# A change to a kernel

A Trainium2 kernel in raw Bass. Each change is traced through the code before it is run; then its result is given, and at the end why.

## The inputs

From the reference program:

~~~python
D_MODEL = 1024
BATCH = 1
SEQ = 256
DEPTH = 1
HEAD_DIM = 64
D_MIX = D_MODEL
N_HEADS_A = (D_MIX // 2) // HEAD_DIM
N_KV_A = 2
N_HEADS_B = (D_MIX // 2) // HEAD_DIM
DILATED_CONFIGS = ((128, 1), (512, 4), (2048, 16))
Q_BLOCK = 128
GRID_W = 64
ROPE_THETA = 10000.0
D_FF = 2816
EPS = 1e-6
NEG_INF = -1e30
A_Q = N_HEADS_A * HEAD_DIM
A_KV = N_KV_A * HEAD_DIM
B_QKV = N_HEADS_B * HEAD_DIM
QKV_COLS = A_Q + 2 * A_KV + 3 * B_QKV
QKV_SPLITS = (A_Q, A_Q + A_KV, A_Q + 2 * A_KV, A_Q + 2 * A_KV + B_QKV, A_Q + 2 * A_KV + 2 * B_QKV)
DEPTH_2 = 2
RG_WIDTH = 512
RG_HEADS = 8
RG_HEAD_DIM = RG_WIDTH // RG_HEADS
RG_CONV = 4
RG_C = 8.0
SB_HEADS = 8
SB_HEAD_DIM = 64
SB_WIDTH = SB_HEADS * SB_HEAD_DIM
SB_QBLOCK = 128
AB_IN = 2 * RG_WIDTH + 3 * SB_WIDTH
AB_MIX = RG_WIDTH + SB_WIDTH
S5_WIDTH = 512
S5_GROUP = 16
S5_GROUPS = S5_WIDTH // S5_GROUP
S5_STATE = 64
MOBA_HEADS = 4
MOBA_HEAD_DIM = 128
MOBA_WIDTH = MOBA_HEADS * MOBA_HEAD_DIM
MOBA_BLOCK = 256
MOBA_TOPK = 3
def setup_inputs(seed=0):
    out = dict(first_inputs(seed))
    for name, value in second_inputs(seed + 1).items():
        if name != "x":
            out[name + "_2"] = value
    return out
def setup_inputs(seed=0):
    import zlib
    import numpy as np
    out = dict(_drawn_inputs(seed))
    spreads = {}
    factors = {'ffn1_post_g': 3.761,
     'mix_post_g': 3.157,
     'q_norm_g': 5.809,
     'k_norm_g': 5.641,
     'ffn2_pre_g': 5.547,
     'ffn2_post_g': 7.597,
     'ab_norm_2': 8.0,
     'ab_conv_b_2': 4.82,
     'ab_gate_a_b_2': 29.134,
     'ab_gate_x_b_2': 24.065,
     'cd_norm_2': 124.736,
     'cd_lam_re_2': 64.0,
     'cd_lam_im_2': 37.76,
     'cd_log_dt_2': 45.064,
     'cd_b_re_2': 53.344,
     'cd_b_im_2': 51.032,
     'cd_c_re_2': 54.144,
     'cd_c_im_2': 52.552,
     'cd_glu_b_2': 200.0,
     'ffn_norm_2': 21.382,
     'final_norm_2': 192.588}
    for name, (base, spread) in spreads.items():
        noise = np.random.default_rng([zlib.crc32(name.encode()), seed]).standard_normal(out[name].shape)
        drawn = base * np.exp(spread * noise) if base else spread * noise
        out[name] = __import__('jax').numpy.asarray(drawn.astype(out[name].dtype))
    for name, factor in factors.items():
        out[name] = (out[name] * factor).astype(out[name].dtype)
    return out
~~~

## The kernel

This version passes the check below. Parts that the changes do not touch are left out, as marked.

~~~python
from contextlib import ExitStack
import math
import numpy as np
import concourse.bass as bass
from concourse import mybir
F32 = mybir.dt.float32
F32R = mybir.dt.float32r
ACT = mybir.ActivationFunctionType
ALU = mybir.AluOpType
AX = mybir.AxisListType
P = 128
SEQ = 256
TT = SEQ // P
D = 1024
KC = D // P
FF = 2816
FCH = FF // P
HD = 64
EPS = 1e-6
NEG = -1e30
# ... lines 21 to 37 left out
COL_GLUB = COL_DSKIP + 4
COL_LR = COL_GLUB + 4
COL_LI = COL_LR + S5_TILES
COL_LDT = COL_LI + S5_TILES
COL_SEL = COL_LDT + S5_TILES
COL_HALFPI = COL_SEL + 2
COL_EPS = COL_HALFPI + 1
# ... lines 45 to 50 stand in the diff
    for k, m in STREAM:
        if (k, m) == (kind, n):
            return at
        at += FCH if k == "ffn" else MIX_IN[m] + MIX_OUT
    return at
FFN_ITEM = [part_base("ffn", n) for n in range(4)]
MIX_ITEM = [part_base("mix", n) for n in range(3)]
N_ITEMS = FFN_ITEM[3] + FCH
UNITS = [sum(MIX_IN[:m]) + MIX_OUT * m for m in range(4)]
class Step:
    def __init__(self, sem):
        self.sem, self.count = sem, 0
    def mark(self, instruction):
        self.count += 1
        instruction.then_inc(self.sem, 1)
    def done(self, engine):
        engine.wait_ge(self.sem, self.count)
def build(nc, a):
    with ExitStack() as ctx:
# ... lines 70 to 74 left out
        hT = [sb("hT_" + part, [P, KC, SEQ], F32R) for part in ("high", "low")]
# ... lines 76 to 93 left out
        chw = sb("chw", [P, 8, SEQ])[:, :, :]
        scratch = sb("scratch", [P, TABLES + 2 * S5_TILES * SEQ])
        ps = ctx.enter_context(nc.psum_tensor("ps", [P, 8 * 512], F32))
        def bank(i, n=1):
            return ps[:, i * 512:(i + n) * 512]
        at, limit = [0], [TABLES + 2 * S5_TILES * SEQ]
        def take(n):
            at[0] += n
            assert at[0] <= limit[0], at[0]
            return scratch[:, at[0] - n:at[0]]
# ... lines 104 to 113 left out
        rope_b = take(2 * TT * 4 * HD).rearrange("p (k t h d) -> p k t h d", k=2, t=TT, h=4)
        qT = [take(4 * SEQ).rearrange("p (c s) -> p c s", s=SEQ) for _ in range(2)]
        kTA = take(SEQ)
        kTB = take(4 * SEQ).rearrange("p (c s) -> p c s", s=SEQ)
        vA = take(TT * P).rearrange("p (t n) -> p t n", t=TT)
        vB = take(TT * 512).rearrange("p (t n) -> p t n", t=TT)
        raw = take(2 * 512).rearrange("p (r n) -> p r n", r=2)
        xn1 = take(512)
        t1 = take(512)
        t2 = take(512)
        rop = take(2 * 512).rearrange("p (r n) -> p r n", r=2)
        pT = [take(2 * 512).rearrange("p (r n) -> p r n", r=2)]
        at[0] = 0
        probs = [take(3 * 512).rearrange("p (r n) -> p r n", r=3)]
# ... lines 128 to 134 stand in the diff
        kS = take(4 * SEQ).rearrange("p (c s) -> p c s", c=4)
        vS = take(TT * 512).rearrange("p (t n) -> p t n", t=TT)
        after = at[0]
        xr = take(4 * (SEQ + 3)).rearrange("p (c s) -> p c s", c=4)
        xc = take(4 * SEQ).rearrange("p (c s) -> p c s", c=4)
        gg = ffn_s
        rgate = take(4 * SEQ).rearrange("p (c s) -> p c s", c=4)
# ... lines 142 to 149 stand in the diff
        uT = take(4 * SEQ).rearrange("p (c s) -> p c s", c=4)
        qM = take(4 * SEQ).rearrange("p (c s) -> p c s", c=4)
        kM = take(4 * SEQ).rearrange("p (c s) -> p c s", c=4)
        vM = take(TT * 512).rearrange("p (t n) -> p t n", t=TT)
        yT = take(4 * SEQ).rearrange("p (c s) -> p c s", c=4)
        after = at[0]
        pc, pw = (chw[:, k:k + 4, :].rearrange("p (r h) s -> p r h s", r=2) for k in (0, 4))
        zz, dC, dS = (take(2 * 512).rearrange("p (r h s) -> p r h s", r=2, h=2) for _ in range(3))
        at[0] = after
        probs.append(take(3 * 512).rearrange("p (r n) -> p r n", r=3))
        pT.append(take(2 * 512).rearrange("p (r n) -> p r n", r=2))
        ssc.append(take(2 * 512).rearrange("p (r n) -> p r n", r=2))
# ... lines 162 to 167 left out
        s5s = {n: small[:, 80 + 16 * k:96 + 16 * k] for k, n in enumerate(["dt", "mag", "th", "k", "t"])}
        def col(k, n=1):
            return cols[:, k:k + n]
        s = {n: sem(n) for n in [
            "x_loaded0", "x_loaded1", "early_loaded", "s5c_loaded", "late_loaded", "ab_loaded", "cd_loaded",
# ... lines 173 to 176 left out
            "ffn_tt0", "mix_tt0",
            "psq_done", "pstd_ready", "gained", "x_ready", "final_ready",
            "proj_done", "proj_free", "raw_ready", "qkvar_ready", "qkstd_ready", "xn_ready", "t2_ready",
            "rop_ready", "ropT_psum", "ropT_evac",
# ... lines 181 to 187 stand in the diff
            "dve_step", "act_step", "pool_step"]}
        gu_loaded = [s["gu_loaded0"], s["gu_loaded1"]]
        dn_loaded = [s["dn_loaded0"], s["dn_loaded1"]]
        def loaded(item):
# ... lines 192 to 197 left out
        def wait_used(engine, g):
            for f in range(4):
                if FFN_ITEM[f] <= g < FFN_ITEM[f] + FCH:
                    engine.wait_ge(s["up_ready"], FCH * f + g - FFN_ITEM[f] + 1)
            for m in range(3):
                if MIX_ITEM[m] <= g < MIX_ITEM[m] + MIX_IN[m] + MIX_OUT:
                    engine.wait_ge(s["proj_done"], UNITS[m] + g - MIX_ITEM[m] + 1)
        def wait_out(engine, p, t):
            if t == 0:
                engine.wait_ge(s["mix_tt0" if p % 2 else "ffn_tt0"], p // 2 + 1)
            elif p % 2 == 0:
                engine.wait_ge(s["down_done"], FCH * (p // 2 + 1))
            else:
                engine.wait_ge(s["proj_done"], UNITS[p // 2 + 1])
        def wait_unit(engine, m, j):
            if m == 0 and j < 7:
                engine.wait_ge(s["raw_ready"], j + 1)
            else:
                engine.wait_ge(s["proj_free"], (j - 6, j + 3, j + 13)[m])
        def rope_heads(r):
            return 2 if r == 2 else 4
        def rope_dst(r):
            if r == 2:
                return kTA.unsqueeze(1)
            dst, u = {0: (qT[0], 0), 1: (qT[0], 1), 3: (qT[1], 0), 4: (qT[1], 1), 5: (kTB, 0),
# ... lines 223 to 232 left out
        for pair in range(8):
            for e in range(2):
                half = slice(64 * e, 64 * e + 64)
# ... lines 236 to 253 left out
        def _(sp_):
# ... lines 255 to 292 left out
        def _(pe):
# ... lines 294 to 334 left out
            def ffn(f, n):
                base, G0 = FFN_ITEM[f], FCH * f
                gate_up(0, base % 2, base, G0, first=n)
                gate_up(1, 1 - base % 2, base + 1, G0 + 1)
                down(0, G0, start=True)
                with pe.Fori(1, FCH // 2) as r:
                    for h in range(2):
                        gate_up(h, (base + h) % 2, r * 2 + (base + h), r * 2 + (G0 + h))
                        down(1 - h, r * 2 + (G0 + h - 1))
                down(1, G0 + FCH - 1, stop=True)
            def project(m, v, n, feature):
                item = MIX_ITEM[m] + v
                sl = item % 2
                pe.wait_ge(s["gu_split"], item + 1)
                if v >= 4:
                    wait_unit(pe, m, v - 4)
                out = bank(v % 4)
                for h in range(2):
                    for k in range(KC):
                        if v == 0 and h == 0:
                            wait_hT(n, k)
                        for pw_, px in PASSES:
                            wk = gu[pw_][:, sl, k * SEQ:(k + 1) * SEQ]
                            cut_ = slice(h * P, (h + 1) * P)
                            lhsT, rhs = ((wk[:, cut_], hT[px][:, k, :]) if feature
                                         else (hT[px][:, k, cut_], wk))
                            i = nc.tensor.matmul(out[:, h * SEQ:(h + 1) * SEQ], lhsT, rhs,
                                                 start=(pw_, px, k) == (0, 0, 0),
                                                 stop=(pw_, px, k) == (1, 0, KC - 1))
                i.then_inc(s["proj_done"], 1)
# ... lines 365 to 440 left out
            ffn(1, 2)
            transposes(3)
            for v in range(4):
                project(1, v, 3, True)
            pe.wait_ge(s["conv_done"], 4)
            pe.wait_ge(s["ab_loaded"], 48)
            for w in range(2):
                for c in range(4):
# ... lines 449 to 496 stand in the diff
            ffn(2, 4)
            transposes(5)
            project(2, 0, 5, True)
            project(2, 1, 5, True)
            wait_unit(pe, 2, 1)
            pe.wait_ge(s["bb_ready"], 4)
# ... lines 503 to 545 left out
        def _(act):
            step = Step(s["act_step"])
            for name, dst in (("ident", ident[:, :]), ("cols", cols[:, :])):
                act.dma_start(dst, a[name]).then_inc(s["early_loaded"], 16)
            def first_constants():
# ... lines 551 to 554 left out
                for name, dst in (("biasB", biasB[:, :, :]), ("axial", axial[:, :, :, :]),
                                  ("qkg", qkg[:, :, :]), ("rope_b", rope_b[:, :, :, :, :])):
                    act.dma_start(dst, a[name]).then_inc(s["late_loaded"], 16)
            def first_exps():
                act.wait_ge(s["s5c_loaded"], 16)
                step.mark(nc.scalar.activation(lam["e"], col(COL_LAM, 4), ACT.Abs))
                nc.scalar.activation(s5s["dt"], col(COL_LDT, S5_TILES), ACT.Exp).then_inc(s["exp_dt"], 1)
                nc.scalar.activation(s5c[:, 2, :], s5c[:, 2, :], ACT.Exp).then_inc(s["exp_dt"], 1)
                step.done(act)
                nc.scalar.activation(lam["e"], lam["e"], ACT.Exp, scale=-1.0).then_inc(s["lam_e"], 1)
# ... lines 565 to 570 left out
            def dn_high_first(f):
                act.wait_ge(dn_loaded[0], loaded(FCH * f))
                nc.scalar.activation(dn[0][:, 0, :], dn_raw[:, 0, :], ACT.Copy).then_inc(s["dn_high"], 1)
# ... lines 574 to 576 left out
            def norm(n):
                for t in range(TT):
                    for half in range(2):
                        if n > 0:
                            act.wait_ge(s["x_ready"], 4 * (n - 1) + 2 * t + half + 1)
# ... lines 582 to 592 left out
                    nc.scalar.activation(st["std"][:, t:t + 1], st["ss"][:, k:k + 1], ACT.Sqrt,
                                         scale=1.0 / D, bias=st["mean0"][:, t:t + 1]) \
# ... lines 595 to 601 left out
            def ffn(f, side={}):
                base, G0 = FFN_ITEM[f], FCH * f
                def step_of(i, r=None):
                    plain, arrived = during(i, r)
                    h, static = i % 2, r is None
                    act.wait_ge(s["gate_ready"], plain(G0 + 1))
                    if not static or G0 + i >= 2:
                        act.wait_ge(s["prod_done"], plain(G0 - 1))
                    nc.scalar.activation(sil_s[:, h, :], bank(4 + h)[:, 0:SEQ], ACT.Silu) \
                      .then_inc(s["silu_ready"], 1)
                    if not static or i < FCH - 1:
                        act.wait_ge(dn_loaded[1 - h], arrived(G0 + 1))
                        if not static or G0 + i > 0:
                            act.wait_ge(s["down_done"], plain(G0))
                        nc.scalar.activation(dn[0][:, 1 - h, :], dn_raw[:, 1 - h, :], ACT.Copy) \
                          .then_inc(s["dn_high"], 1)
                    sl = (base + i) % 2
                    if not static or base + i + 2 < N_ITEMS:
                        act.wait_ge(gu_loaded[sl], arrived(base + 2))
                        act.wait_ge(s["up_ready"], plain(G0 + 1))
                        nc.scalar.activation(gu[0][:, sl, :], gu_raw[:, sl, :], ACT.Copy) \
                          .then_inc(s["gu_high"], 1)
                step_of(0)
                step_of(1)
                first = 2
                for i in range(2, FCH, 2):
                    if i < FCH - 2 and not (side.keys() & {i, i + 1}):
                        continue
                    if i > first:
                        with act.Fori(first // 2, i // 2) as r:
                            for h in range(2):
                                step_of(h, r)
                    for k in (i, i + 1):
                        step_of(k)
                        if k in side:
                            side[k]()
                    first = i + 2
            def evacuate(m, v, dst, func=ACT.Copy):
                gu_high(MIX_ITEM[m] + v + 2)
                act.wait_ge(s["proj_done"], UNITS[m] + v + 1)
                src = bank(v % 4).rearrange("p (h s) -> p h s", h=2)
                nc.scalar.activation(dst, src, func).then_inc(s["proj_free"], 1)
# ... lines 644 to 650 left out
            def post(p):
                c = 1.0 if p % 2 else 4.0
                warm_sqrt()
                for t in range(TT):
                    wait_out(act, p, t)
                    for half in range(2):
# ... lines 657 to 662 left out
                        if half == 0:
                            step.mark(nc.scalar.activation(
                                st["pmean0"][:, t:t + 1], st["pss"][:, k:k + 1], ACT.Identity,
                                scale=c / D, bias=col(COL_EPS + (p % 2 == 0))))
                    step.done(act)
                    nc.scalar.activation(st["pstd"][:, t:t + 1], st["pss"][:, k:k + 1], ACT.Sqrt,
                                         scale=c / D, bias=st["pmean0"][:, t:t + 1]) \
                      .then_inc(s["pstd_ready"], 1)
            def attention(heads):
                first, last = heads[0]["a"], heads[-1]["a"]
                for e in range(first, last + 4):
# ... lines 674 to 685 left out
                    if first <= g <= last:
# ... lines 687 to 690 left out
                        nc.scalar.activation(h["pT"], bank(3 + g % 2), ACT.Copy).then_inc(s["pt_ready"], 1)
                    g = e - 3
                    if first <= g <= last and heads[g - first]["heads_out"] is not None:
                        act.wait_ge(s["v_done"], g + 1)
                        src, c = heads[g - first]["heads_out"]
                        nc.scalar.activation(hT[0][:, c, :], src, ACT.Copy).then_inc(s["o_high"], 1)
# ... lines 697 to 714 left out
            for v in range(9):
                if v < 7:
# ... lines 717 to 724 left out
                    nc.scalar.activation(raw[:, v % 2, 0:TT * w].rearrange("p (t n) -> p t n", t=TT),
                                         src[:, :, 0:w], ACT.Copy).then_inc(s["raw_ready"], 1)
# ... lines 727 to 731 left out
                else:
                    evacuate(0, v, vB[:, :, (v - 7) * SEQ:(v - 6) * SEQ])
                if 0 <= v - 1 < 7:
                    rope_in_out(v - 1)
            attention(heads1)
# ... lines 737 to 743 stand in the diff
            def trig_tables(jb, half):
                tS, tC = tabS[:, 4 * jb:4 * jb + 4, :], tabC[:, 4 * jb:4 * jb + 4, :]
                if half == 0:
                    act.wait_ge(s["angles"], jb + 1)
                    step.mark(nc.scalar.activation(tC, tS, ACT.Abs))
                    step.done(act)
                    nc.scalar.activation(tC, tC, ACT.Sin, bias=col(COL_HALFPI), scale=-1.0) \
# ... lines 751 to 780 stand in the diff
                step.mark(nc.scalar.activation(rga[:, c, :], rgate[:, c, :], ACT.Exp,
                                               scale=lam["neg8"][:, c:c + 1]))
            step.done(act)
# ... lines 784 to 826 stand in the diff
            act.dma_start(cc[:, 0:2, :, :], a["cc"]).then_inc(s["cd_loaded"], 16)
            act.dma_start(glu, a["glu"]).then_inc(s["cd_loaded"], 16)
            norm_out(4)
            next_splits(2)
            ffn(2)
# ... lines 832 to 834 left out
            for v in range(8):
                u = v % 2
                dst = ((uT, qM, kM)[v // 2][:, 2 * u:2 * u + 2, :] if v < 6
# ... lines 838 to 841 left out
            for c in range(4):
                act.wait_ge(s["y_sum"], c + 1)
                nc.scalar.activation(yT[:, c, :], yT[:, c, :], ACT.Gelu_apprx_tanh).then_inc(s["y_gelu"], 1)
            for c in range(4):
                act.wait_ge(s["glu_psum"], c + 1)
                nc.scalar.activation(uT[:, c, :], bank(4 + c)[:, 0:SEQ], ACT.Sigmoid,
                                     bias=col(COL_GLUB + c)).then_inc(s["glu_sig"], 1)
            for c in range(4):
                act.wait_ge(s["s5_y"], c + 1)
                nc.scalar.activation(hT[0][:, c, :], yT[:, c, :], ACT.Copy).then_inc(s["s5_high"], 1)
# ... lines 852 to 861 left out
        def _(dve):
            step = Step(s["dve_step"])
            def gu_low(g):
                dve.wait_ge(s["gu_high"], g + 1)
                nc.vector.tensor_tensor(gu[1][:, g % 2, :], gu_raw[:, g % 2, :], gu[0][:, g % 2, :],
                                        ALU.subtract).then_inc(s["gu_split"], 1)
# ... lines 868 to 870 left out
            def next_splits(f):
                if f:
                    gu_low(FFN_ITEM[f] + 1)
                dve.wait_ge(s["dn_high"], FCH * f + 1)
                nc.vector.tensor_tensor(dn[1][:, 0, :], dn_raw[:, 0, :], dn[0][:, 0, :], ALU.subtract) \
                  .then_inc(s["dn_split"], 1)
            def low_of(c, src, name, value, done):
                dve.wait_ge(s[name], value)
                nc.vector.tensor_tensor(hT[1][:, c, :], src, hT[0][:, c, :], ALU.subtract) \
                  .then_inc(s[done], 1)
# ... lines 881 to 906 left out
            def ffn(f, side={}):
                base, G0 = FFN_ITEM[f], FCH * f
                def step_of(i, r=None):
                    plain, arrived = during(i, r)
                    h, static = i % 2, r is None
                    dve.wait_ge(s["silu_ready"], plain(G0 + 1))
                    dve.wait_ge(s["up_ready"], plain(G0 + 1))
                    if not static or G0 + i >= 2:
                        dve.wait_ge(s["act_ready"], plain(G0 - 1))
                    nc.vector.tensor_tensor(prod_s[:, h, :], sil_s[:, h, :], bank(6 + h)[:, 0:SEQ],
                                            ALU.mult).then_inc(s["prod_done"], 1)
                    dve.wait_ge(s["prod_done"], plain(G0 + 1))
                    if not static or G0 + i >= 2:
                        dve.wait_ge(s["down_done"], plain(G0 - 1))
                    nc.vector.tensor_copy(act_s[0][:, h, :], prod_s[:, h, :]).then_inc(s["act_high"], 1)
                    dve.wait_ge(s["act_high"], plain(G0 + 1))
                    nc.vector.tensor_tensor(act_s[1][:, h, :], prod_s[:, h, :], act_s[0][:, h, :],
                                            ALU.subtract).then_inc(s["act_ready"], 1)
                    if not static or i < FCH - 1:
                        dve.wait_ge(s["dn_high"], plain(G0 + 2))
                        nc.vector.tensor_tensor(dn[1][:, 1 - h, :], dn_raw[:, 1 - h, :],
                                                dn[0][:, 1 - h, :], ALU.subtract) \
                          .then_inc(s["dn_split"], 1)
                    sl = (base + i) % 2
                    if not static or base + i + 2 < N_ITEMS:
                        dve.wait_ge(s["gu_high"], plain(base + 3))
                        nc.vector.tensor_tensor(gu[1][:, sl, :], gu_raw[:, sl, :], gu[0][:, sl, :],
                                                ALU.subtract).then_inc(s["gu_split"], 1)
                step_of(0)
                step_of(1)
                first = 2
                for i in range(2, FCH, 2):
                    if i < FCH - 2 and not (side.keys() & {i, i + 1}):
                        continue
                    if i > first:
                        with dve.Fori(first // 2, i // 2) as r:
                            for h in range(2):
                                step_of(h, r)
                    for k in (i, i + 1):
                        step_of(k)
                        if k in side:
                            side[k]()
                    first = i + 2
            def post_normed(p):
# ... lines 951 to 960 left out
                for t in range(TT):
# ... lines 962 to 966 left out
                    for half in range(2):
                        hs = halves[half]
                        nc.vector.scalar_tensor_tensor(x[:, t, hs], postw[:, t, hs], rinv, x[:, t, hs],
                                                       ALU.mult, ALU.add).then_inc(s["x_ready"], 1)
# ... lines 971 to 973 left out
            def post_plain(p):
                for t in range(TT):
                    wait_out(dve, p, t)
                    for half in range(2):
                        hs = slice(half * 512, (half + 1) * 512)
                        nc.vector.tensor_tensor(x[:, t, hs], x[:, t, hs], bank(2 * t + half), ALU.add) \
                          .then_inc(s["x_ready"], 1)
# ... lines 981 to 984 left out
            def attention(heads):
                first, last = heads[0]["a"], heads[-1]["a"]
                for e in range(first, last + 4):
                    if e == first and heads[0]["bias"] is not None:
                        dve.wait_ge(s["biasM_loaded"], 16)
                    if e <= last:
# ... lines 991 to 998 left out
                            nc.vector.tensor_scalar(stat[:, n_, 0:2], stat[:, n_, 0:2], -h["scale"], None,
                                                    ALU.mult).then_inc(s["max_ready"], 1)
                        else:
                            if e >= first + 2 and heads[e - first - 2]["bias"] is not None:
                                dve.wait_ge(s["p_ready"], e - 1)
                            for t in range(TT):
                                step.mark(nc.vector.tensor_tensor_reduce(
                                    out=h["exp_in"][:, t * SEQ:(t + 1) * SEQ],
                                    in0=scores[:, t * SEQ:(t + 1) * SEQ], in1=h["bias"][:, t, :],
                                    scale=h["scale"], scalar=-3e38, op0=ALU.add, op1=ALU.max,
# ... lines 1009 to 1023 left out
                    if first <= g <= last and heads[g - first]["heads_out"] is not None:
                        src, c = heads[g - first]["heads_out"]
                        done = c + 1 if first == 0 else 8 + c - 3
# ... lines 1027 to 1050 left out
            dve.wait_ge(s["s5_arg"], 1)
            nc.vector.reciprocal(s5c[:, 2, :], chw[:, 4, :]).then_inc(s["s5_rden"], 1)
            def flat(tab):
                return tab.rearrange("p t h d -> p (t h d)")
            for r in range(7):
# ... lines 1056 to 1062 left out
                if r < 3:
# ... lines 1064 to 1069 left out
                    nc.vector.tensor_scalar(qk["var"][:, 0:nh], qk["ss"][:, 0:nh], 1.0 / HD, EPS,
                                            ALU.mult, ALU.add).then_inc(s["qkvar_ready"], 1)
# ... lines 1072 to 1101 left out
            dve.wait_ge(s["zeroed"], 1)
            for c in range(4):
                step.mark(nc.vector.tensor_scalar(xc[:, c, :], xr[:, c, 0:SEQ], col(COL_CONV + c),
                                                  col(COL_CONVB + c), ALU.mult, ALU.add))
            for tap in range(1, 4):
                step.done(dve)
                for c in range(4):
                    i = nc.vector.scalar_tensor_tensor(xc[:, c, :], xr[:, c, tap:tap + SEQ],
                                                       col(COL_CONV + 4 * tap + c), xc[:, c, :],
                                                       ALU.mult, ALU.add)
                    if tap < 3:
# ... lines 1113 to 1119 stand in the diff
            step.mark(nc.vector.tensor_tensor(asq, rga[:, :, :], rga[:, :, :], ALU.mult))
            step.done(dve)
            step.mark(nc.vector.scalar_tensor_tensor(rgate[:, :, :], asq, 1.0, rgate[:, :, :],
                                                     ALU.add, ALU.mult))
# ... lines 1124 to 1131 stand in the diff
            step.done(dve)
# ... lines 1133 to 1173 stand in the diff
            next_splits(2)
            ffn(2)
            post_plain(4)
            norm_low(5)
            dve.wait_ge(s["trig"], 8)
            def both(tab, j):
                return tab[:, j, :].unsqueeze(1).broadcast_to([P, 2, SEQ])
            def s5_modulate(j):
# ... lines 1182 to 1184 left out
                bu = bank(4 + j % 2).rearrange("p (h s) -> p h s", h=2)
# ... lines 1186 to 1226 left out
        def _(pool):
# ... lines 1228 to 1253 left out
            nc.gpsimd.tensor_tensor(A[4], A[4], A[5], ALU.add).then_inc(s["s5_arg"], 1)
# ... lines 1255 to 1257 left out
            pool.wait_ge(s["x_ready"], 4)
# ... lines 1259 to 1279 left out
            pool.wait_ge(s["x_ready"], 8)
# ... lines 1281 to 1292 left out
            tt(lam["acc"], lam["acc"], lam["pos"], ALU.add)
# ... lines 1294 to 1297 left out
            for jb in range(4):
                g = slice(4 * jb, 4 * jb + 4)
                for j in range(4 * jb, 4 * jb + 4):
                    step.mark(nc.gpsimd.tensor_scalar(tabS[:, j, :], trow[:, :], s5s["th"][:, j:j + 1],
                                                      None, ALU.mult))
                step.done(pool)
                ang, k, t = tabS[:, g, :], tabC[:, g, :], chw[:, 4:8, :]
# ... lines 1305 to 1312 stand in the diff
            tt(cs, mag, cs, ALU.mult)
            ts(cs, cs, 1.0, None, ALU.subtract, ALU.bypass)
            tt(sn, mag, sn, ALU.mult)
            tt(A[4], cs, lr, ALU.mult)
            tt(A[5], sn, li, ALU.mult)
            tt(A[4], A[4], A[5], ALU.add)
            tt(A[5], sn, lr, ALU.mult)
            tt(A[6], cs, li, ALU.mult)
            tt(A[5], A[5], A[6], ALU.subtract)
# ... lines 1322 to 1325 left out
            tt(A[0], A[0], A[1], ALU.subtract)
            tt(A[1], A[4], bi, ALU.mult)
            tt(A[2], A[5], br, ALU.mult)
            tt(A[1], A[1], A[2], ALU.add)
            for part in range(2):
                for g in range(2):
# ... lines 1332 to 1356 stand in the diff
            tt_(cc[:, 1, :, :], cc[:, 1, :, :], -1.0, None, ALU.mult).then_inc(s["cc_ready"], 1)
            def s5_sum(j):
                pool.wait_ge(s["s5_mod"], 2 * (j + 1))
                r = j % 2
                nc.gpsimd.tensor_tensor(pc[:, r, 0, :], pc[:, r, 0, :], pw[:, r, 1, :], ALU.add) \
                  .then_inc(s["zin_ready"], 1)
                nc.gpsimd.tensor_tensor(pc[:, r, 1, :], pc[:, r, 1, :], pw[:, r, 0, :], ALU.subtract) \
# ... lines 1364 to 1375 left out
def kernel(**inputs):
# ... lines 1377 to 1382 left out
    def ffn_gu(gate, up):
        return np.stack([by_rows(m).reshape(P, KC, FCH, P) for m in (gate, up)], axis=1) \
                 .transpose(3, 0, 1, 2, 4).reshape(FCH, P, GU)
    def mix_gu(blocks):
        wide = np.concatenate(blocks, axis=1)
        return by_rows(wide).reshape(P, KC, -1, SEQ).transpose(2, 0, 1, 3).reshape(-1, P, GU)
    pairs = [c + 4 * e for c in range(4) for e in range(2)]
    qkv, wo = w["w_qkv"][0], w["w_out"][0]
    qa = qkv[:, :512].reshape(D, 8, HD)[:, pairs].reshape(D, 512)
    wo = np.concatenate([wo[:512].reshape(8, HD, D)[pairs].reshape(512, D), wo[512:]])
    ab, cd = w["ab_w_in_2"][0], w["cd_w_in_2"][0]
    wgu = np.concatenate([
# ... lines 1395 to 1401 stand in the diff
    wdn = np.concatenate([w[n][i] for n, i in (("ffn1_w_down", 0), ("ffn2_w_down", 0),
                                               ("ffn_w_down_2", 0), ("ffn_w_down_2", 1))])
    wdn = wdn.reshape(4 * FCH, P, D)
    def column(v):
# ... lines 1406 to 1408 left out
    ldt_n = np.broadcast_to(ldt[:, None], (G, N))
# ... lines 1410 to 1420 left out
        return np.repeat(v.reshape(4, 8, N).transpose(1, 0, 2), PG, axis=0).reshape(P, 4 * N)
# ... lines 1422 to 1433 left out
    gbd = np.zeros((2, HD, 2, 4, 2, HD), f32)
    for e in range(2):
        gbd[e, :, :, :, e, :] = gates[:, :, e].transpose(2, 0, 1, 3)
    gbd = gbd.reshape(P, 2, 4, P)
# ... lines 1438 to 1450 left out
    rope_b = np.stack(rope_tables([angles(t, HD)]), axis=1)
    rope_b = np.repeat(rope_b[:, :, :, None, :], 4, axis=3)
    s5in = np.concatenate([s5c.reshape(P, 5 * SEQ), np.broadcast_to(t.astype(f32), (P, SEQ))], axis=1)
    diff = t[None, :] - t[:, None]
    count = (np.abs(diff) <= 64).astype(f32)
# ... lines 1456 to 1458 left out
    biasB = np.where(count > 0, np.log(np.maximum(count, 1)) * HD ** 0.5, NEG).astype(f32)
    biasB = biasB.reshape(TT, P, SEQ).transpose(1, 0, 2)
    slopes = 2.0 ** (-8.0 * np.arange(1, 5) / 4)
    biasM = np.where(diff <= 0, slopes[:, None, None] * diff * P ** 0.5, NEG).astype(f32)
    biasM = biasM.reshape(4, TT, P, SEQ).transpose(2, 0, 1, 3)
# ... lines 1464 to 1476 stand in the diff
    arrays, args = {}, {}
    for name, v in data.items():
        arrays["in_" + name] = np.ascontiguousarray(v)
        args[name] = nc.dram_tensor("in_" + name, v.shape, F32, kind="ExternalInput").ap()
# ... lines 1481 to 1484 left out
~~~

## The check

Each version is built for the chip and then run in the instruction-level simulator with its race detector on. The run must end, and the outputs must be finite and agree with the reference within bounds. A version can fail by a data race, a semaphore race, a deadlock, NaN or inf, wrong values, a read of memory that it has not written, or a refusal by the build. The simulator fills memory that was never written with NaN and refuses most reads of bytes that still belong to an earlier tile. The race detector takes semaphore waits and drains, with what follows from them, as order. Queue order serves between TensorE's matmuls and transposes, except in the row-tile case below; on another engine it does not order a compute instruction's write after an earlier compute instruction's read, whatever the distance. It also counts as data races, when nothing orders them, two engines on one PSUM bank and 32-partition quadrant, reads included; two matmuls from different row tiles of one tiling mode into one bank and quadrant; and two Pool instructions in which different Q7 cores both read or both write the same 16 partitions, the cores being counted from each operand's start partition. A wait on an engine's compute instruction covers its earlier compute instructions. Most reads of SBUF or PSUM bytes last written under another tensor's name are refused, padding included.

## Change 1, to the kernel above

~~~diff
--- before.py
+++ after.py
@@ -45,6 +45,8 @@
 N_COLS = COL_EPS + 2
 MIX_IN = (9, 10, 8)
 MIX_OUT = 4
+STICK_BANK = (4, 6, 0, 2)
+STICK_OUT = (4, 6, 5, 7)
 STREAM = [("ffn", 0), ("mix", 0), ("ffn", 1), ("mix", 1), ("ffn", 2), ("mix", 2), ("ffn", 3)]
 def part_base(kind, n):
     at = 0
@@ -128,7 +130,7 @@
         ssc = [raw]
         at[0], limit[0] = TABLES - 2048, TABLES
         tri = take(2 * P).rearrange("p (k m) -> p k m", k=2)
-        masks = take(2 * 384).rearrange("p (k m) -> p k m", k=2)
+        mask = take(384)
         gbd = take(2 * 4 * P).rearrange("p (w c m) -> p w c m", w=2, c=4)
         at[0], limit[0] = 0, TABLES - 2048
         qS = take(4 * SEQ).rearrange("p (c s) -> p c s", c=4)
@@ -142,8 +144,10 @@
         igate = take(4 * SEQ).rearrange("p (c s) -> p c s", c=4)
         rga = take(4 * SEQ).rearrange("p (c s) -> p c s", c=4)
         at[0] = after
-        zs, lg, sp = (take(2 * 768).rearrange("p (r h s) -> p r h s", r=2, h=2) for _ in range(3))
-        wz = chw[:, 0:6, :].rearrange("p a b -> p (a b)").rearrange("p (r h s) -> p r h s", r=2, h=2)
+        zs = take(4 * 768).rearrange("p (b h s) -> p b h s", b=4, h=2)
+        lg = [take(768).rearrange("p (h s) -> p h s", h=2) for _ in range(2)]
+        lg += [chw[:, 3 * k:3 * k + 3, :].rearrange("p a b -> p (a b)").rearrange("p (h s) -> p h s", h=2)
+               for k in range(2)]
         glu = scratch[:, TABLES - 2048:TABLES].rearrange("p (k m) -> p k m", k=4)
         biasM = chw.rearrange("p (m t) k -> p m t k", m=4)
         at[0] = 0
@@ -181,7 +185,7 @@
             "s_ready", "max_ready", "p_ready", "pn_ready", "pt_psum", "pt_ready", "v_done", "o_high", "o_ready",
             "tables_ready", "exp_dt", "lam_e", "lam_den", "lam_rden", "lam_s", "s5_arg", "s5_trig", "s5_rden", "angles", "trig",
             "zeroed", "conv_done", "gates_done", "rg_act", "rg_q", "rg_sqrt", "rg_ix", "rg_y", "rg_high", "rg_done",
-            "z_psum", "z_evac", "z_abs", "z_log", "sp_raw", "sp_ready", "zm_ready", "r_psum", "t_ready",
+            "z_psum", "z_evac", "z_log", "sp_ready", "r_psum", "t_ready",
             "w_ready", "sbo_psum", "sbo_high", "sbo_done",
             "bb_ready", "cc_ready", "bu_done", "s5_mod", "zin_ready", "s5_scan", "s5_dem", "y_done", "y_sum",
             "y_gelu", "glu_psum", "glu_sig", "s5_y", "s5_high", "s5_done",
@@ -449,48 +453,46 @@
                     i = nc.tensor.matmul(bank(4 + 2 * w, 2)[:, c * SEQ:(c + 1) * SEQ], gbd[:, w, c, :],
                                          xc[:, c, :], start=True, stop=True)
             i.then_inc(s["gates_done"], 1)
-            for v in range(4, 10):
-                project(1, v, 3, v // 2 != 3)
-            pe.wait_ge(s["rg_done"], 4)
-            wait_unit(pe, 1, 9)
+            for v in range(4, 9):
+                project(1, v, 3, v < 8)
             def stick_scores(b):
-                if b >= 2:
-                    pe.wait_ge(s["z_evac"], b - 1)
                 for e in range(2):
                     r0 = slice(64 * e, 64 * e + 64)
-                    z = bank(2 * (b % 2) + e)
+                    z = bank(STICK_BANK[b] + e)
                     nc.tensor.matmul(z[:, 0:SEQ], kS[r0, b, 0:P], qS[r0, b, :], start=True, stop=True)
                     i = nc.tensor.matmul(z[:, SEQ:384], kS[r0, b, P:SEQ], qS[r0, b, P:SEQ],
                                          start=True, stop=True)
                 i.then_inc(s["z_psum"], 1)
             def stick_sums(b):
                 pe.wait_ge(s["sp_ready"], b + 1)
-                if b >= 1:
-                    pe.wait_ge(s["t_ready"], b)
                 for e in range(2):
-                    R = bank(4 + e)
-                    w = sp[:, b % 2, e, :]
+                    R = bank(STICK_BANK[b] + e)
+                    w = lg[b][:, e, :]
                     nc.tensor.matmul(R[:, 0:SEQ], tri[:, 0, :], w[:, 0:SEQ], start=True, stop=False)
                     nc.tensor.matmul(R[:, P:SEQ], tri[:, 1, :], w[:, SEQ:384], start=False, stop=True)
                     i = nc.tensor.matmul(R[:, SEQ:384], tri[:, 0, :], w[:, SEQ:384], start=True, stop=True)
                 i.then_inc(s["r_psum"], 1)
             def stick_values(b):
                 pe.wait_ge(s["w_ready"], b + 1)
-                if b >= 2:
-                    pe.wait_ge(s["sbo_done"], b - 1)
                 for e in range(2):
-                    o = bank(6 + b % 2)[64 * e:64 * e + 64, :]
-                    w = wz[:, b % 2, e, :]
+                    o = bank(STICK_OUT[b])[64 * e:64 * e + 64, :]
+                    w = zs[:, b, e, :]
                     v = vS[:, :, (2 * b + e) * HD:(2 * b + e + 1) * HD]
                     nc.tensor.matmul(o[:, 0:SEQ], v[:, 0, :], w[:, 0:SEQ], start=True, stop=False)
                     i = nc.tensor.matmul(o[:, P:SEQ], v[:, 1, :], w[:, SEQ:384], start=False, stop=True)
                 i.then_inc(s["sbo_psum"], 1)
+            pe.wait_ge(s["rg_act"], 4)
+            wait_unit(pe, 1, 7)
             stick_scores(0)
+            project(1, 9, 3, False)
             stick_scores(1)
+            wait_unit(pe, 1, 9)
+            stick_scores(2)
+            stick_scores(3)
+            stick_sums(0)
             for b in range(4):
-                stick_sums(b)
-                if b + 2 < 4:
-                    stick_scores(b + 2)
+                if b + 1 < 4:
+                    stick_sums(b + 1)
                 stick_values(b)
             project_out(1, lambda k: ("rg_done", k + 1) if k < 4 else ("sbo_done", k - 3))
             transposes(4)
@@ -737,7 +739,7 @@
             out_splits(0)
             post(1)
             norm(2)
-            for name, dst in (("tri", tri), ("masks", masks), ("gbd", gbd)):
+            for name, dst in (("tri", tri), ("mask", mask), ("gbd", gbd)):
                 act.dma_start(dst, a[name]).then_inc(s["ab_loaded"], 16)
             norm_out(2)
             next_splits(1)
@@ -751,30 +753,30 @@
                       .then_inc(s["trig"], 1)
                 else:
                     nc.scalar.activation(tS, tS, ACT.Sin).then_inc(s["trig"], 1)
-            ffn(1, {FCH - 10 + 2 * jb + half: (lambda jb=jb, half=half: trig_tables(jb, half))
+            def s5_coefficients():
+                act.wait_ge(s["s5_arg"], 1)
+                nc.scalar.activation(chw[:, 0, :], chw[:, 0, :], ACT.Exp).then_inc(s["s5_trig"], 1)
+                nc.scalar.activation(s5s["mag"], s5s["mag"], ACT.Exp).then_inc(s["s5_trig"], 1)
+                nc.scalar.activation(chw[:, 2, :], chw[:, 1, :], ACT.Sin).then_inc(s["s5_trig"], 1)
+                step.mark(nc.scalar.activation(chw[:, 3, :], chw[:, 1, :], ACT.Abs))
+                step.done(act)
+                nc.scalar.activation(chw[:, 3, :], chw[:, 3, :], ACT.Sin, bias=col(COL_HALFPI), scale=-1.0) \
+                  .then_inc(s["s5_trig"], 1)
+            ffn(1, {2: s5_coefficients} | {FCH - 10 + 2 * jb + half: (lambda jb=jb, half=half: trig_tables(jb, half))
                     for jb in range(4) for half in range(2)})
             post(2)
             norm(3)
             norm_out(3)
             for v in range(2):
                 evacuate(1, v, xr[:, 2 * v:2 * v + 2, 3:])
-            act.wait_ge(s["s5_arg"], 1)
-            nc.scalar.activation(chw[:, 0, :], chw[:, 0, :], ACT.Exp).then_inc(s["s5_trig"], 1)
-            nc.scalar.activation(s5s["mag"], s5s["mag"], ACT.Exp).then_inc(s["s5_trig"], 1)
-            nc.scalar.activation(chw[:, 2, :], chw[:, 1, :], ACT.Sin).then_inc(s["s5_trig"], 1)
-            step.mark(nc.scalar.activation(chw[:, 3, :], chw[:, 1, :], ACT.Abs))
-            step.done(act)
-            nc.scalar.activation(chw[:, 3, :], chw[:, 3, :], ACT.Sin, bias=col(COL_HALFPI), scale=-1.0) \
-              .then_inc(s["s5_trig"], 1)
             for v in range(2, 4):
-                evacuate(1, v, qS[:, 2 * (v % 2):2 * (v % 2) + 2, :])
+                evacuate(1, v, gg[:, 2 * (v % 2):2 * (v % 2) + 2, :], ACT.Gelu_apprx_tanh)
             act.wait_ge(s["gates_done"], 1)
             for w, dst, bias in ((0, rgate, COL_BA), (1, igate, COL_BX)):
                 for c in range(4):
                     step.mark(nc.scalar.activation(dst[:, c, :], bank(4 + 2 * w, 2)[:, c * SEQ:(c + 1) * SEQ],
                                                    ACT.Sigmoid, bias=col(bias + c)))
-            for v in range(4, 6):
-                evacuate(1, v, kS[:, 2 * (v % 2):2 * (v % 2) + 2, :])
+            evacuate(1, 4, qS[:, 0:2, :])
             step.done(act)
             act.wait_ge(s["lam_s"], 1)
             for c in range(4):
@@ -784,43 +786,38 @@
             for c in range(4):
                 nc.scalar.activation(rgate[:, c, :], rgate[:, c, :], ACT.Tanh,
                                      scale=lam["pos8"][:, c:c + 1]).then_inc(s["rg_act"], 1)
+            evacuate(1, 5, qS[:, 2:4, :])
             act.wait_ge(s["rg_q"], 1)
             nc.scalar.activation(rgate[:, :, :], rgate[:, :, :], ACT.Sqrt).then_inc(s["rg_sqrt"], 1)
-            for v in range(6, 8):
-                evacuate(1, v, vS[:, :, (v % 2) * SEQ:(v % 2 + 1) * SEQ])
-            for v in range(8, 10):
-                evacuate(1, v, gg[:, 2 * (v % 2):2 * (v % 2) + 2, :], ACT.Gelu_apprx_tanh)
+            evacuate(1, 6, kS[:, 0:2, :])
             for c in range(4):
                 act.wait_ge(s["rg_y"], c + 1)
                 nc.scalar.activation(hT[0][:, c, :], xc[:, c, :], ACT.Copy).then_inc(s["rg_high"], 1)
+            evacuate(1, 7, kS[:, 2:4, :])
+            for v in range(8, 10):
+                evacuate(1, v, vS[:, :, (v % 2) * SEQ:(v % 2 + 1) * SEQ])
             act.wait_ge(s["rg_done"], 4)
-            def stick_copy(b):
-                act.wait_ge(s["z_psum"], b + 1)
-                if b >= 2:
-                    act.wait_ge(s["zm_ready"], b - 1)
-                    act.wait_ge(s["sp_raw"], b - 1)
-                nc.scalar.activation(zs[:, b % 2, :, :], bank(2 * (b % 2), 2)
-                                     .rearrange("p (e q) -> p e q", e=2)[:, :, 0:384],
-                                     ACT.Copy, scale=HD ** -0.5).then_inc(s["z_evac"], 1)
-            def stick_log(b):
-                act.wait_ge(s["z_abs"], b + 1)
-                step.mark(nc.scalar.activation(lg[:, b % 2, :, :], lg[:, b % 2, :, :], ACT.Exp))
-                step.done(act)
-                nc.scalar.activation(lg[:, b % 2, :, :], lg[:, b % 2, :, :], ACT.Ln, bias=1.0) \
-                  .then_inc(s["z_log"], 1)
-            stick_copy(0)
-            stick_log(0)
-            stick_copy(1)
+            act.wait_ge(s["bb_ready"], 4)
             for b in range(4):
-                if b + 1 < 4:
-                    stick_log(b + 1)
+                act.wait_ge(s["z_evac"], b + 1)
+                step.mark(nc.scalar.activation(lg[b], zs[:, b, :, :], ACT.Abs))
+            for b in range(4):
+                if b == 0:
+                    step.done(act)
+                step.mark(nc.scalar.activation(lg[b], lg[b], ACT.Exp, scale=-1.0))
+            step.done(act)
+            for b in range(4):
+                nc.scalar.activation(lg[b], lg[b], ACT.Ln, bias=1.0).then_inc(s["z_log"], 1)
+            def stick_high(b):
+                act.wait_ge(s["sbo_psum"], b + 1)
+                nc.scalar.activation(hT[0][:, 4 + b, :], bank(STICK_OUT[b])[:, 0:SEQ], ACT.Copy) \
+                  .then_inc(s["sbo_high"], 1)
+            for b in range(4):
                 act.wait_ge(s["t_ready"], b + 1)
-                nc.scalar.activation(wz[:, b % 2, :, :], wz[:, b % 2, :, :], ACT.Exp).then_inc(s["w_ready"], 1)
-                if b + 2 < 4:
-                    stick_copy(b + 2)
-                act.wait_ge(s["sbo_psum"], b + 1)
-                nc.scalar.activation(hT[0][:, 4 + b, :], bank(6 + b % 2)[:, 0:SEQ], ACT.Copy) \
-                  .then_inc(s["sbo_high"], 1)
+                nc.scalar.activation(zs[:, b, :, :], zs[:, b, :, :], ACT.Exp).then_inc(s["w_ready"], 1)
+                if b:
+                    stick_high(b - 1)
+            stick_high(3)
             out_splits(1)
             warm_sqrt()
             norm(4)
@@ -1113,7 +1110,7 @@
                         step.mark(i)
                     else:
                         i.then_inc(s["conv_done"], 1)
-            for v in range(2, 6):
+            for v in range(2, 5):
                 gu_low(MIX_ITEM[1] + v + 2)
             dve.wait_ge(s["rg_act"], 4)
             asq = xr[:, :, 0:SEQ]
@@ -1124,8 +1121,7 @@
             step.done(dve)
             nc.vector.tensor_scalar(rgate[:, :, :], rgate[:, :, :], 1e-34, None, ALU.max) \
               .then_inc(s["rg_q"], 1)
-            for v in range(6, 8):
-                gu_low(MIX_ITEM[1] + v + 2)
+            gu_low(MIX_ITEM[1] + 5 + 2)
             dve.wait_ge(s["rg_sqrt"], 1)
             dve.wait_ge(s["rg_ix"], 1)
             step.mark(nc.vector.tensor_tensor(rgate[:, :, :], rgate[:, :, :], igate[:, :, :], ALU.mult))
@@ -1133,41 +1129,41 @@
             for c in range(4):
                 step.mark(nc.vector.tensor_tensor_scan(xc[:, c, :], rga[:, c, :], rgate[:, c, :], 0.0,
                                                        ALU.mult, ALU.add))
+            gu_low(MIX_ITEM[1] + 6 + 2)
             step.done(dve)
-            for v in range(8, 10):
-                gu_low(MIX_ITEM[1] + v + 2)
-            wait_unit(dve, 1, 9)
+            wait_unit(dve, 1, 3)
             for c in range(4):
                 nc.vector.tensor_tensor(xc[:, c, :], xc[:, c, :], gg[:, c, :], ALU.mult) \
                   .then_inc(s["rg_y"], 1)
             for c in range(4):
                 low_of(c, xc[:, c, :], "rg_high", c + 1, "rg_done")
+            gu_low(MIX_ITEM[1] + 7 + 2)
             dve.wait_ge(s["rg_done"], 4)
-            def stick_abs(b):
-                dve.wait_ge(s["z_evac"], b + 1)
+            dve.wait_ge(s["ab_loaded"], 48)
+            def both_banks(b):
+                return bank(STICK_BANK[b], 2).rearrange("p (e q) -> p e q", e=2)[:, :, 0:384]
+            def stick_mask(b):
+                dve.wait_ge(s["z_psum"], b + 1)
+                nc.vector.scalar_tensor_tensor(zs[:, b, :, :], both_banks(b), HD ** -0.5,
+                                               mask.unsqueeze(1).broadcast_to([P, 2, 384]),
+                                               ALU.mult, ALU.add).then_inc(s["z_evac"], 1)
+            gu_low(MIX_ITEM[1] + 8 + 2)
+            stick_mask(0)
+            gu_low(MIX_ITEM[1] + 9 + 2)
+            for b in range(1, 4):
+                stick_mask(b)
+            for b in range(4):
+                dve.wait_ge(s["z_log"], b + 1)
+                nc.vector.scalar_tensor_tensor(lg[b], zs[:, b, :, :], 0.0, lg[b], ALU.max, ALU.add) \
+                  .then_inc(s["sp_ready"], 1)
+            for b in range(4):
+                dve.wait_ge(s["r_psum"], b + 1)
+                nc.vector.tensor_tensor(zs[:, b, :, :], zs[:, b, :, :], both_banks(b), ALU.subtract) \
+                  .then_inc(s["t_ready"], 1)
                 if b >= 2:
-                    dve.wait_ge(s["sp_raw"], b - 1)
-                nc.vector.scalar_tensor_tensor(lg[:, b % 2, :, :], zs[:, b % 2, :, :], -1.0,
-                                               zs[:, b % 2, :, :], ALU.mult, ALU.min) \
-                  .then_inc(s["z_abs"], 1)
-            stick_abs(0)
-            for b in range(4):
-                if b + 1 < 4:
-                    stick_abs(b + 1)
-                dve.wait_ge(s["z_log"], b + 1)
-                if b >= 2:
-                    dve.wait_ge(s["r_psum"], b - 1)
-                nc.vector.scalar_tensor_tensor(sp[:, b % 2, :, :], zs[:, b % 2, :, :], 0.0,
-                                               lg[:, b % 2, :, :], ALU.max, ALU.add) \
-                  .then_inc(s["sp_raw"], 1)
-                dve.wait_ge(s["r_psum"], b + 1)
-                dve.wait_ge(s["zm_ready"], b + 1)
-                R = bank(4, 2).rearrange("p (e q) -> p e q", e=2)[:, :, 0:384]
-                nc.vector.tensor_tensor(wz[:, b % 2, :, :], wz[:, b % 2, :, :], R, ALU.subtract) \
-                  .then_inc(s["t_ready"], 1)
-                if b:
-                    low_of(3 + b, bank(6 + (b - 1) % 2)[:, 0:SEQ], "sbo_high", b, "sbo_done")
-            low_of(7, bank(7)[:, 0:SEQ], "sbo_high", 4, "sbo_done")
+                    low_of(2 + b, bank(STICK_OUT[b - 2])[:, 0:SEQ], "sbo_high", b - 1, "sbo_done")
+            for b in range(2, 4):
+                low_of(4 + b, bank(STICK_OUT[b])[:, 0:SEQ], "sbo_high", b + 1, "sbo_done")
             out_splits(1)
             post_plain(3)
             norm_low(4)
@@ -1305,8 +1301,6 @@
                 reduce_angle(ang, k, t, (C1, C2))
                 nc.gpsimd.tensor_scalar(ang, ang, 3.1415925, -3.1415925, ALU.min, ALU.max) \
                   .then_inc(s["angles"], 1)
-            pool.wait_ge(s["x_ready"], 12)
-            nc.gpsimd.memset(xr[:, :, 0:3], 0.0).then_inc(s["zeroed"], 1)
             pool.wait_ge(s["s5_trig"], 4)
             pool.wait_ge(s["s5_rden"], 1)
             mag, sn, cs = A[0], A[2], A[3]
@@ -1332,25 +1326,11 @@
                     nc.gpsimd.tensor_scalar(bb[:, part, :, g, :],
                                             A[part].rearrange("p (c n) -> p c n", n=HD),
                                             col(COL_SEL + g), None, ALU.mult).then_inc(s["bb_ready"], 1)
+            pool.wait_ge(s["x_ready"], 12)
+            nc.gpsimd.memset(xr[:, :, 0:3], 0.0).then_inc(s["zeroed"], 1)
             pool.wait_ge(s["rg_act"], 4)
             nc.gpsimd.tensor_tensor(igate[:, :, :], igate[:, :, :], xc[:, :, :], ALU.mult) \
               .then_inc(s["rg_ix"], 1)
-            pool.wait_ge(s["rg_done"], 4)
-            def stick_exponent(b):
-                pool.wait_ge(s["z_evac"], b + 1)
-                if b >= 2:
-                    pool.wait_ge(s["sbo_psum"], b - 1)
-                for e in range(2):
-                    i = nc.gpsimd.tensor_tensor(wz[:, b % 2, e, :], zs[:, b % 2, e, :], masks[:, 1, :],
-                                                ALU.add)
-                i.then_inc(s["zm_ready"], 1)
-            for b in range(4):
-                stick_exponent(b)
-                pool.wait_ge(s["sp_raw"], b + 1)
-                for e in range(2):
-                    i = nc.gpsimd.tensor_tensor(sp[:, b % 2, e, :], sp[:, b % 2, e, :], masks[:, 0, :],
-                                                ALU.mult)
-                i.then_inc(s["sp_ready"], 1)
             pool.wait_ge(s["cd_loaded"], 32)
             tt_ = nc.gpsimd.tensor_scalar
             tt_(cc[:, 2, :, :], cc[:, 0, :, :], -1.0, None, ALU.mult)
@@ -1395,7 +1375,7 @@
         ffn_gu(w["ffn1_w_gate"][0], w["ffn1_w_up"][0]),
         mix_gu([qa, qkv[:, 512:], wo]),
         ffn_gu(w["ffn2_w_gate"][0], w["ffn2_w_up"][0]),
-        mix_gu([ab[:, :512], ab[:, 1024:], ab[:, 512:1024], w["ab_w_out_2"][0]]),
+        mix_gu([ab, w["ab_w_out_2"][0]]),
         ffn_gu(w["ffn_w_gate_2"][0], w["ffn_w_up_2"][0]),
         mix_gu([cd, w["cd_w_out_2"][0]]),
         ffn_gu(w["ffn_w_gate_2"][1], w["ffn_w_up_2"][1])])
@@ -1464,13 +1444,13 @@
     k = np.arange(P)
     tri = np.stack([k[:, None] >= k[None, :], np.ones((P, P), bool)], axis=1).astype(f32)
     past = k[:, None] < np.concatenate([t, t[:P]])[None, :]
-    masks = np.stack([past, np.where(past, 0, NEG)], axis=1).astype(f32)
+    mask = np.where(past, 0, NEG).astype(f32)
     data = {
         "x": w["x"][0].reshape(TT, P, D).transpose(1, 0, 2), "wgu": wgu, "wdn": wdn,
         "ident": np.eye(P, dtype=f32), "cols": cols, "ffn1_post_g": w["ffn1_post_g"][0],
         "mix_post_g": w["mix_post_g"][0], "ffn2_post_g": w["ffn2_post_g"][0],
         "final_norm": w["final_norm_2"], "s5in": s5in, "biasB": biasB, "axial": axial,
-        "rope_b": rope_b, "tri": tri, "masks": masks,
+        "rope_b": rope_b, "tri": tri, "mask": mask,
         "biasM": biasM, "glu": glu, "qkg": qkg, "cc": cc, "gbd": gbd,
     }
     nc = bacc.Bacc("TRN2", target_bir_lowering=False, num_devices=1)
~~~

### Trace

1. Hunks in order.
   - Constants `STICK_BANK` and `STICK_OUT` are added.
   - `masks` (768 columns) becomes `mask` (384).
   - `zs` becomes four 768-column slots. `lg` becomes two scratch slots plus two in `chw` rows 0 to 5. `sp` and `wz` go.
   - Semaphores `z_abs`, `sp_raw`, `zm_ready` go.
   - PE: projections 4 to 8, scores 0, projection 9, scores 1 to 3, then sums and values, on the new banks.
   - ACT: `mask` is loaded. The S5 coefficients move into `ffn(1)` at step 2. The evacuations are reordered, with the `rg_high` copies between units 6 and 7. The stick activations are rewritten.
   - DVE: the `gu_low` calls are re-spaced, `wait_unit(dve, 1, 9)` becomes `wait_unit(dve, 1, 3)`, and the stick work is rewritten.
   - Pool: the `xr` memset moves after the S5 coefficients, and the stick work goes.
   - Host: the `ab` columns stay in natural order, and `mask` is built.

2. Space. `tri` 256 + `mask` 384 + `gbd` 1024 = 1664 columns of the 2048 window. `zs` 3072 + two `lg` slots of 768 = 4608, equal to the old 3·1536. `chw` rows 0 to 5 hold 6·256 = 1536, two slots. All fit.

3. Column order. Natural `ab` gives units 0,1 to `xr`, 2,3 to the gate, 4,5 to q, 6,7 to k and 8,9 to v. `project(1, v, 3, v < 8)` makes only 8 and 9 token-major, and `evacuate` sends 2,3 to `gg`, 4,5 to `qS`, 6,7 to `kS`, 8,9 to `vS`. The layout agrees.

4. Weight-slot progress: can PE, ACT and DVE block each other? `project(1, v)` needs `gu_split` of item base+v, which is the `gu_low` written with v-2.
   - Projections 4, 5 and 6 need `gu_low` v = 2, 3, 4, all before DVE's `rg_act` wait.
   - Projection 7 needs v = 5, before `rg_sqrt`.
   - Projection 8 needs v = 6, before `rg_y`.
   - Projection 9 needs `gu_low(MIX_ITEM[1] + 7 + 2)`, which stands after the four `low_of(..., "rg_high", c + 1, "rg_done")`.
   - That last `gu_low` waits for `gu_high` in `evacuate(1, 7)`, which needs only projection 7.

   Each wait is met, so there is no cycle here.

5. What do projections 7, 8 and 9 read? `project` uses `hT[px][:, k, :]` or `hT[px][:, k, cut_]` for all k from 0 to 7, so chunks 0 to 3 of `hT[0]` and `hT[1]` are operands of every unit. There is one such pair of tensors: `hT = [sb("hT_" + part, [P, KC, SEQ], F32R) for part in ("high", "low")]`.

6. Who overwrites those chunks, and when? ACT executes `nc.scalar.activation(hT[0][:, c, :], xc[:, c, :], ACT.Copy).then_inc(s["rg_high"], 1)` after `evacuate(1, 6, kS[:, 0:2, :])` and before `evacuate(1, 7, ...)`. Its only new wait is `rg_y`. In the old code `rg_y` came after `wait_unit(dve, 1, 9)`, that is `proj_free` >= 12, and ACT had evacuated all ten units first. Now DVE waits `wait_unit(dve, 1, 3)`, `proj_free` >= 6, so units 0 to 3 only.

7. Does some other chain order projection 7 before that copy? ACT's own latest `proj_done` wait is `UNITS[1] + 7` in `evacuate(1, 6)`, which covers projections 0 to 6. DVE's `gu_low(MIX_ITEM[1] + 6 + 2)` waits `gu_high` of base+8, issued in the same `evacuate(1, 6)`. That item reuses the slot of base+6, which again implies projection 6. Pool's `rg_ix` depends on `rg_act`, which is earlier. Projection 7's `proj_done` is first awaited in `evacuate(1, 7)`, after the copies. Nothing orders its reads of `hT[0]` chunks 0 to 3 before the ACT writes, nor after: projection 7 waits only for `gu_split` from v = 5 and for unit 3. The engines are unsynchronised without a semaphore, by the Trainium skill's architecture page, so this is a race between a PE read and an ACT write.

8. Projection 8 has the same defect. Its `gu_split` comes from v = 6, and it waits for unit 4. `low_of` likewise writes `hT[1]` chunks 0 to 3 beside it. Projection 9 is different: its `gu_split` comes after the `low_of` calls, which wait on `rg_high`, so it is ordered after the overwrite. It then multiplies recurrent-branch outputs in chunks 0 to 3 by the v weights. Half of v would be wrong on every schedule, with no race for that unit.

9. Stick banks.
   - Scores 0 and 1 write banks 4,5 and 6,7 after `rg_act` reached 4, later than the ACT sigmoid reads.
   - Scores 2 and 3 write banks 0 to 3 after `wait_unit(pe, 1, 9)`.
   - The two row tiles go to different banks.
   - `stick_sums(b)` reuses the score banks after `sp_ready`, later than all DVE mask reads.
   - Values 0 to 3 write banks 4, 6, 5, 7 after `w_ready`, which follows `t_ready` for R(0) and R(1).
   - `project_out` starts after values(3), so `t_ready` was 4 before banks 0 to 3 could be rewritten.

   No conflict is found.

10. Stick waits.
    - PE runs sums 0, sums 1, values 0, sums 2, values 1, sums 3, values 2, values 3.
    - DVE issues four `sp_ready`, then t(0) to t(3) as `r_psum` arrives.
    - ACT's `stick_high(b - 1)` follows exponent b.
    - DVE's `low_of(4)` at b = 2 needs `sbo_high` 1, given after exponent 1.

    This part ends cleanly.

11. Stick numbers. A masked score is about -1e30. `Abs` gives 1e30, `Exp` with scale -1 gives 0, `Ln` with bias 1 gives 0, and max(zs, 0) adds 0. The last `Exp` gives 0. All stay finite.

12. `lg[2]` and `lg[3]` overwrite `chw` rows 0 to 5 only after `bb_ready` 4, the last Pool reads of `A`. The moved coefficients wait on `s5_arg`; the lines that write `s5s["mag"]` and the place of `bb` are left out, and no finding rests on them.

13. Weighing. Two faults share one cause, the early reuse of `hT` chunks 0 to 3. The unordered access of projection 7 (and 8) against the ACT copy into `hT[0]` exists on every schedule as a missing order, and it is met before the outputs can be compared. The corrupt operand of projection 9 would give wrong values behind it. The forecast is that the race detector will stop this version on `hT_high`.

Verdict before the run: it fails with a data race (chance of passing: 3 in 100).

### Result

The version failed with a data race.

~~~text
RaceCondition: Single-core race (core 0)
WRITE(hT_high) without proper synchronization with prior op READ(hT_high) which is PE instruction #3853, but this WRITE is only synchronized with PE instructions through #3826.
Prior Instruction I-2278 :  PE Matmult out=[dt.float32@ps_set+1792:[[4096, 128], [1, 256]]] in=[dt.float32r@hT_high_set:[[2048, 128], [1, 256]], dt.float32r@gu_low_set+128:[[4096, 128], [1, 128]]] start_tensor_calc=False stop_tensor_calc=False tile_size=(128, 128) tile_position=(0, 0) 
Current Instruction I-4868 : ACT Activation wait:S[rg_y]>=1 out=[dt.float32r@hT_high_set:[[2048, 128], [1, 256]]] in=[dt.float32@scratch_set+4108:[[19200, 128], [1, 256]], 0, 1, 0] func=ActivationFunctionType.Copy  update:S[rg_high]++1
~~~

## Trying a fix

Steps 6 and 7 found this: ACT's I-4868, the `rg_high` copy into `hT_high`, is ordered only through PE #3826, while projection 7's matmul, I-2278 (#3853), still reads chunk 0. Steps 8 and 9 give units 8 and 9 likewise. Both overwrites must follow projection 9, fed by an earlier `gu_low`.

~~~diff
--- before.py
+++ after.py
@@ -791,10 +791,10 @@
             nc.scalar.activation(rgate[:, :, :], rgate[:, :, :], ACT.Sqrt).then_inc(s["rg_sqrt"], 1)
             evacuate(1, 6, kS[:, 0:2, :])
+            evacuate(1, 7, kS[:, 2:4, :])
+            for v in range(8, 10):
+                evacuate(1, v, vS[:, :, (v % 2) * SEQ:(v % 2 + 1) * SEQ])
             for c in range(4):
                 act.wait_ge(s["rg_y"], c + 1)
                 nc.scalar.activation(hT[0][:, c, :], xc[:, c, :], ACT.Copy).then_inc(s["rg_high"], 1)
-            evacuate(1, 7, kS[:, 2:4, :])
-            for v in range(8, 10):
-                evacuate(1, v, vS[:, :, (v % 2) * SEQ:(v % 2 + 1) * SEQ])
             act.wait_ge(s["rg_done"], 4)
             act.wait_ge(s["bb_ready"], 4)
@@ -1136,7 +1136,7 @@
                 nc.vector.tensor_tensor(xc[:, c, :], xc[:, c, :], gg[:, c, :], ALU.mult) \
                   .then_inc(s["rg_y"], 1)
+            gu_low(MIX_ITEM[1] + 7 + 2)
             for c in range(4):
                 low_of(c, xc[:, c, :], "rg_high", c + 1, "rg_done")
-            gu_low(MIX_ITEM[1] + 7 + 2)
             dve.wait_ge(s["rg_done"], 4)
             dve.wait_ge(s["ab_loaded"], 48)
~~~

ACT now passes the `proj_done` wait of unit 9 before the copies, and `low_of` follows them through `rg_high`, so both `hT` tensors keep their inputs. Projection 9 gets its weights because `gu_low` for v = 7 needs only `evacuate(1, 7)`, so no cycle appears. Semaphore totals and space stay the same. The remaining risk is a fault hidden behind the race, chiefly in the stick part or in the place of `bb`, now written before `x_ready` 12. Chance of passing: 82 in 100.

The patched version passed the check.

The run confirms that the patched order passes the check (not run on a chip). It cures the fault: the copies stand behind ACT's evacuations through unit 9, and `low_of` follows them through `rg_high`. The patch gives up the overlap of those copies with projections 7 and 8; projection 9 already came after them. The rest of the change stays. Units 8 and 9 are both dealt with in step 8, not in steps 8 and 9 as the text before the patch has it; step 9 is about the stick banks. No run tested either hunk alone; by the code, moving the copies without moving `gu_low` would deadlock at projection 9.

## Why change 1 failed

The rule is the check's: a write on one engine after a read on another is unordered unless semaphore waits or drains, or what follows from them, order it. Before the change, `wait_unit(dve, 1, 9)` held `rg_y` back until all ten units were evacuated, and ACT's own queue put those evacuations ahead of the copies.

The Trainium skill's architecture overview calls such unsynchronised access a real hazard, so a chip may corrupt projections 7 and 8 in the failing version. By its code, projection 9 always reads overwritten chunks there.

The trace in hindsight. The forecast before change 1 was right. Steps 6 and 7 decided it.

One loose claim stands in step 4: "which needs only projection 7". On ACT's queue in the failing version, `evacuate(1, 7)` also stands behind four `rg_y` waits; DVE raises those first, so the conclusion of no cycle holds.

The failing run settles projection 7. It did not reach projection 8's race or projection 9's wrong operand, both from step 8. The patched version has neither: `evacuate` through unit 9 precedes the copies, and `low_of` follows `rg_high`.

Step 12 named the left-out lines and rested no finding on them. Steps 9 to 11 agree with the printed code. The failing run did not report on them, and the patched version passed with the stick part unchanged.

To carry over. When evacuations and a copy that reuses an input buffer are reordered, or a wait on projections is weakened, list every later projection that still reads the buffer and find the wait that covers the last one. When moving the reuse later, also check what waits on it and which scratch its source shares.
